# A change to a kernel

A Trainium2 kernel in Tile. Each change is traced through the code before it is run; then its result is given, and at the end why.

## The inputs

From the reference program:

~~~python
D_MODEL = 1024
BATCH = 1
SEQ = 256
DEPTH = 2
GRID_W = 64
HEAD_DIM = 64
POOL_WIDTH = D_MODEL // 4
POOL_WINDOWS = (2, 4, 8, 16)
POOL_GROUP = POOL_WIDTH // len(POOL_WINDOWS)
RWKV_WIDTH = D_MODEL // 4
RWKV_HEADS = RWKV_WIDTH // HEAD_DIM
DECAY_LORA = 32
AAA_LORA = 32
GATE_LORA = 64
GN_EPS = 64e-5
RWKV_IN = 3 * RWKV_WIDTH + 2 * DECAY_LORA + 2 * AAA_LORA + GATE_LORA
ATTN_WIDTH = D_MODEL // 2
ATTN_HEADS = ATTN_WIDTH // HEAD_DIM
ATTN_KV_HEADS = ATTN_HEADS // 4
ATTN_KV_WIDTH = ATTN_KV_HEADS * HEAD_DIM
Q_BLOCK = 128
ROPE_THETA = 10000.0
QK_EPS = 1e-6
IN_WIDTH = POOL_WIDTH + RWKV_IN + ATTN_WIDTH + 2 * ATTN_KV_WIDTH
N_GROUPS = 4
EXPERTS_PER_GROUP = 8
N_EXPERTS = N_GROUPS * EXPERTS_PER_GROUP
TOP_K = 2
EXPERT_HIDDEN = D_MODEL // 2
MOE_BLOCK = 256
DEEPNORM_ALPHA = float((2 * DEPTH) ** 0.25)
DEEPNORM_BETA = float((8 * DEPTH) ** -0.25)
LN_EPS = 1e-5
kernel_name = "hybrid_pool_rwkv7_axialgqa_hiermoe_encoder"
~~~

The reference program's inputs, by name, type and shape:

~~~text
x: float32 [1, 256, 1024]
w_in: float32 [2, 1024, 1984]
mu_prev: float32 [2, 960]
mu_next: float32 [2, 960]
pool_w: float32 [2, 4, 64, 64]
pool_scale: float32 [2, 256]
rw_w0: float32 [2, 2, 256]
rw_w_up: float32 [2, 2, 32, 256]
rw_a0: float32 [2, 2, 256]
rw_a_up: float32 [2, 2, 32, 256]
rw_g_up: float32 [2, 64, 256]
rw_k_k: float32 [2, 256]
rw_k_a: float32 [2, 256]
rw_r_k: float32 [2, 4, 64]
rw_gn_g: float32 [2, 256]
rw_gn_b: float32 [2, 256]
q_norm: float32 [2, 64]
k_norm: float32 [2, 64]
w_o: float32 [2, 1024, 1024]
ln1_g: float32 [2, 1024]
ln1_b: float32 [2, 1024]
router_group: float32 [2, 1024, 4]
router_group_b: float32 [2, 4]
router_expert: float32 [2, 1024, 32]
router_expert_b: float32 [2, 32]
exp_gate: float32 [2, 32, 1024, 512]
exp_up: float32 [2, 32, 1024, 512]
exp_down: float32 [2, 32, 512, 1024]
ln2_g: float32 [2, 1024]
ln2_b: float32 [2, 1024]
~~~

## The kernel

This version passes the check below. Parts that the changes do not touch are left out, as marked.

~~~python
import math
from contextlib import ExitStack
import concourse.bass as bass
import concourse.tile as tile
from concourse import mybir
from concourse._compat import with_exitstack
F32 = mybir.dt.float32
I32 = mybir.dt.int32
U32 = mybir.dt.uint32
AF = mybir.ActivationFunctionType
OP = mybir.AluOpType
AX = mybir.AxisListType
DEPTH = 2
T = 256
D = 1024
HD = 64
NE = 32
CH = 64
ALPHA = float((2 * DEPTH) ** 0.25)
KAPPA = math.exp(-0.5)
LN_EPS = 1e-5
GN_EPS = 64e-5
QK_EPS = 1e-6
NCP = 36
C_UP = NCP
C_GUP = C_UP + 512
C_PW = C_GUP + 256
C_RT = C_PW + 128
C_BR = C_RT + 320
C_LN = C_BR + 40 + 256
C_TOT = C_LN + 32
K_ID, K_BLK, K_TRI, K_AM = 0, 128, 256, 384
K_LN = K_AM + 256
K_L16 = K_LN + 32
K_I32 = K_L16 + 128
K_BM = K_I32 + 32
K_IOTA = K_BM + 2
K_COS = K_IOTA + 64
K_SIN = K_COS + 128
K_RC = K_SIN + 128
K_TOT = K_RC + 512
PLAN = [1, 0, 1, 1, 3, 0, 1, 2, 0, 0, 1, 1, 1, 2, 1, 0, 1, 1, 0, 0, 1, 2, 2, 0, 1, 2, 0, 2, 0, 0, 0, 0, 4, 0, 1, 2, 3, 1, 0, 1, 1, 0, 0, 4, 0, 0, 1, 0, 0, 2, 0, 1, 1, 1, 1, 1, 2, 0, 2, 3]
CUT = 0
RING = 4
RING2 = 3
SETS_SIG = "sigmoid_and_others"
SETS_EXP = "natural_log_exp_and_others"
SETS_SILU = "silu_and_others"
@with_exitstack
def tile_encoder(ctx: ExitStack, tc: tile.TileContext, x_tok, x_t, w_a0, w_a1, w_b0, w_b1, w_o,
                 cols, ln_rows, consts, e_gate, e_up, e_down, out):
    nc = tc.nc
    V, A, G, PE = nc.vector, nc.scalar, nc.gpsimd, nc.tensor
    PSUM = bass.MemoryType.PSUM
    cp = ctx.enter_context(tc.tile_pool(name="const", bufs=1))
    wp = ctx.enter_context(tc.tile_pool(name="ring", bufs=RING))
    xp = ctx.enter_context(tc.tile_pool(name="x", bufs=2))
    ctx.enter_context(tc.manual_schedule())
    def x8(name):
        return xp.tile([128, 2, D], F32, name=name, tag="x8", bufs=2)
    def x8t(name):
        return xp.tile([128, 8, T], F32, name=name, tag="x8", bufs=2)
    def ring(src, n=4096):
        w = wp.tile([128, 4096], F32, name="w", tag="w", bufs=RING)
        nc.sync.dma_start(out=w[:, :n], in_=src)
        return w[:, :n]
    def load_cols(l, eng=None):
        t_ = cp.tile([128, C_TOT], F32, name="ly", tag="ly", bufs=1)
        (eng or nc.sync).dma_start(out=t_, in_=cols[l])
        return t_
# ... lines 71 to 73 left out
    P = load_cols(0, nc.scalar)
    kc = cp.tile([128, K_TOT], F32, name="kc")
    wa1 = ring(w_a1[0])
    nc.scalar.dma_start(out=kc, in_=consts)
    x = x8("x")
    ident = kc[:, K_ID:K_ID + 128]
    blk = kc[:, K_BLK:K_BLK + 128]
    tri = kc[:, K_TRI:K_TRI + 128]
    amask = [kc[:, K_AM + 128 * d:K_AM + 128 * d + 128] for d in range(2)]
    lmask = kc[:, K_LN:K_LN + 32]
    m16 = [kc[:, K_L16 + 64 * d:K_L16 + 64 * d + 64] for d in range(2)]
    eye32 = kc[:, K_I32:K_I32 + 32]
    bsel = kc[:, K_BM:K_BM + 2]
    iota = kc[:, K_IOTA:K_IOTA + 64]
    cosc = kc[:, K_COS:K_COS + 128].rearrange("p (i d) -> p i d", i=2)
    sinc = kc[:, K_SIN:K_SIN + 128].rearrange("p (i d) -> p i d", i=2)
    rcnt = kc[:, K_RC:K_RC + 512].rearrange("p (j t) -> p j t", j=2)
    A.preload_act_table_set(SETS_SIG)
    zero = cp.tile([128, 512], mybir.dt.bfloat16, name="zero")
    G.memset(zero, 0.0)
    eps = cp.tile([128, 6], F32, name="eps")
    for n, v in enumerate((LN_EPS, GN_EPS, QK_EPS, 16.0 * math.log(2.0), -0.5, 1.0)):
        G.memset(eps[:, n:n + 1], v)
    smask = cp.tile([128, 512], F32, name="smask")
    G.memset(smask, 1.0)
    G.memset(smask.rearrange("p (c t) -> p c t", t=64)[:, :, 0:1], 0.0)
    ones = cp.tile([128, 128], F32, name="ones")
    G.memset(ones, 1.0)
    TTf = []
    for d in range(2):
        t_ = cp.tile([128, 8, 64], F32, name=f"TTf{d}")
        G.memset(t_, 0.0)
        TTf.append(t_)
    eye64 = cp.tile([128, 64], F32, name="eye64")
    lnc = cp.tile([128, 376], F32, name="lnc")
    lnc = {"rt": lnc[:, 0:320].rearrange("p (k e) -> p k e", k=8), "br": lnc[:, 320:360],
           "g2": lnc[:, 360:368], "b2": lnc[:, 368:376]}
    def clear(ps):
        PE.matmul(ps, lhsT=zero[:, 0:128], rhs=zero, start=True, stop=False, skip_group_check=True)
    def acc(ps, lhsT, rhs):
        PE.matmul(ps, lhsT=lhsT, rhs=rhs, start=False, stop=True, skip_group_check=True)
    def mm(ps, lhsT, rhs, start=True, stop=True, pos=None):
        if pos is None:
            PE.matmul(ps, lhsT=lhsT, rhs=rhs, start=start, stop=stop)
        else:
            PE.matmul(ps, lhsT=lhsT, rhs=rhs, start=start, stop=stop, tile_position=pos)
    def rsqrt_act(dst, src, bias, scale=1.0):
        A.activation(dst, src, AF.Ln, bias=bias, scale=scale)
        A.activation(dst, dst, AF.Exp, scale=-0.5)
    def half(h2):
        return slice(64 * h2, 64 * h2 + 64)
    def quad(q4):
        return slice(32 * q4, 32 * q4 + 32)
    def ln_core(pool, v, i):
        st = pool.tile([128, 2, 6], F32, name="lnst", tag="lnst", bufs=2)
        for h in range(2):
            V.bn_stats(st[:, h], v[:, i, 512 * h:512 * h + 512])
        mv = pool.tile([128, 5], F32, name="lnmv", tag="lnmv", bufs=2)
        V.bn_aggr(mv[:, 0:2], st)
        V.tensor_scalar(mv[:, 2:3], mv[:, 1:2], LN_EPS, None, op0=OP.add)
        G.tensor_tensor(mv[:, 3:4], mv[:, 2:3], eps[:, 4:5], op=OP.pow)
        V.scalar_tensor_tensor(mv[:, 4:5], mv[:, 0:1], -1.0, mv[:, 3:4], op0=OP.mult, op1=OP.mult)
        A.activation(v[:, i, 512:], v[:, i, 512:], AF.Identity, scale=mv[:, 3:4], bias=mv[:, 4:5])
        V.tensor_scalar(v[:, i, 0:512], v[:, i, 0:512], mv[:, 0:1], mv[:, 3:4], op0=OP.subtract, op1=OP.mult)
    def mixer(mix, pr, P, lnc, x, xT, wA0, wA1, wB0, wB1, wo):
        def s2(shape, name):
            return mix.tile(shape, F32, name=name, tag="r", bufs=16)
        def s4(shape, name):
            return mix.tile(shape, F32, name=name, tag="s4", bufs=6)
        def s1(shape, name):
            return mix.tile(shape, F32, name=name, tag="s1", bufs=6)
        def c2(shape, name):
            return mix.tile(shape, F32, name=name, tag="c2", bufs=6)
        def tiny(shape, name, bufs=1):
            return mix.tile(shape, F32, name=name, tag=name, bufs=bufs)
        def bank(name):
            return pr.tile([128, 512], F32, name=name, tag="r", bufs=5)
        def bankc(name):
            return pr.tile([128, 512], F32, name=name, tag="c", bufs=3)
        def col(n, rows=128):
            return P[0:rows, n:n + 1]
        def proj(bk, w, off, rows=128):
            ps = bk("pj")[0:rows, 0:256]
            for k in range(8):
                mm(ps, w[:, k, off:off + rows], xT[:, k], start=(k == 0), stop=(k == 7))
            return ps
        c0 = tiny([128, 8], "c0")
        kac = tiny([128, 2], "kac")
        def shift(ps, dst, m, rows=128):
            A.activation(dst, ps, AF.Copy, scale=c0[0:rows, m:m + 1])
            V.scalar_tensor_tensor(dst[:, 1:], ps[:, :T - 1], col(m, rows), dst[:, 1:], op0=OP.mult, op1=OP.add)
            V.scalar_tensor_tensor(dst[:, :T - 1], ps[:, 1:], col(8 + m, rows), dst[:, :T - 1],
                                   op0=OP.mult, op1=OP.add)
        ypl = tiny([128, 2, T], "ypl")
        oT = tiny([128, 4, T], "oT")
        def side():
            PW = T + 16
            dts = []
            for j in range(2):
                u = tiny([128, PW], "pu")
                G.memset(u[:, 0:8], 0.0)
                G.memset(u[:, PW - 8:PW], 0.0)
                ps = bankc("pj")[:, 0:256]
                for k in range(8):
                    mm(ps, wB0[:, k, 128 * j:128 * j + 128], xT[:, k], start=(k == 0), stop=(k == 7))
                    if k == 3:
                        yield
                A.copy(u[:, 8:8 + T], ps)
                sa = tiny([128, PW], "psa")
                sbb = tiny([128, PW], "psb")
                G.tensor_tensor(sa[:, 1:PW], u[:, 0:PW - 1], u[:, 1:PW], op=OP.add)
                if j == 0:
                    G.tensor_tensor(sbb[64:128, 8:8 + T], sa[64:128, 7:7 + T], sa[64:128, 9:9 + T], op=OP.add)
                    G.tensor_copy(sbb[0:64, 8:8 + T], sa[0:64, 8:8 + T])
                else:
                    G.tensor_tensor(sbb[:, 2:PW - 1], sa[:, 1:PW - 2], sa[:, 3:PW], op=OP.add)
                    G.tensor_tensor(sa[:, 4:PW - 3], sbb[:, 2:PW - 5], sbb[:, 6:PW - 1], op=OP.add)
                    G.tensor_tensor(sbb[64:128, 8:8 + T], sa[64:128, 4:4 + T], sa[64:128, 12:12 + T], op=OP.add)
                    G.tensor_copy(sbb[0:64, 8:8 + T], sa[0:64, 8:8 + T])
                dt_ = tiny([128, T], "pd", 2)
                G.tensor_tensor(dt_, sbb[:, 8:8 + T], rcnt[:, j], op=OP.mult)
                G.tensor_tensor(dt_, dt_, u[:, 8:8 + T], op=OP.subtract)
                dts.append(dt_)
                yield
            qn_b = P[:, C_BR + 40:C_BR + 40 + 256].rearrange("p (a d) -> p a d", a=4)
            def trig(tab, n, name):
                t_ = tiny([128, 2, 64], name)
                G.tensor_tensor(t_, tab, qn_b[:, n:n + 1].to_broadcast([128, 2, 64]), op=OP.mult)
                return t_
            gck, gsk, gcq, gsq = trig(cosc, 2, "gck"), trig(sinc, 3, "gsk"), trig(cosc, 0, "gcq"), trig(sinc, 1, "gsq")
            def rope(ps, nh, gc, gs, i, name):
                p4 = ps.rearrange("p (h d) -> p h d", h=nh)
                o = c2([128, nh, 64], name)
                t2 = c2([128, nh, 64], name + "t")
                V.tensor_tensor(o, p4, gc[:, i:i + 1].to_broadcast([128, nh, 64]), op=OP.mult)
                for hf in range(2):
                    V.tensor_tensor(t2[:, :, 32 * hf:32 * hf + 32], p4[:, :, 32 - 32 * hf:64 - 32 * hf],
                                    gs[:, i:i + 1, 32 * hf:32 * hf + 32].to_broadcast([128, nh, 32]), op=OP.mult)
                G.tensor_tensor(o, o, t2, op=OP.add)
                return o
            def rms(ps, nh, name):
                sq_ = c2([128, nh, 64], name + "q")
                A.activation(sq_.rearrange("p h d -> p (h d)"), ps, AF.Square)
                ss = tiny([128, nh], name + "s", 2)
                V.tensor_reduce(ss, sq_, axis=AX.X, op=OP.add)
                rsqrt_act(ss, ss, eps[:, 2:3], scale=1.0 / HD)
                return ss
# ... lines 221 to 237 left out
            def q_tr(i):
                pt = bankc("pqt")
                for a in range(4):
                    PE.transpose(pt[:, 128 * a:128 * a + 128], qrs[i][:, 128 * a:128 * a + 128], ident)
                A.copy(qT[:, :, 128 * i:128 * i + 128], pt.rearrange("p (a t) -> p a t", a=4))
            for i in range(2):
# ... lines 244 to 250 left out
                rq.append(r_)
                qrs.append(rope(ps, 8, gcq, gsq, i, "qr").rearrange("p h d -> p (h d)"))
                yield
                if i == 0:
                    pkt = bankc("pkt")
                    for n in range(2):
                        PE.transpose(pkt[:, 128 * n:128 * n + 128], krs[n].rearrange("p h d -> p (h d)"), ident)
                    A.copy(kT, pkt[:, 0:256])
                    yield
            for j in range(2):
                ps = bankc("pl")
                for g in range(2):
                    mm(ps[half(g), 0:T], P[half(g), C_PW + 64 * j:C_PW + 64 * j + 64], dts[j][half(g)])
                A.activation(ypl[:, j], ps[:, 0:T], AF.Copy, scale=col(34 + j))
            yield
            q_tr(0)
            yield
            q_tr(1)
            yield
            rt = P[:, C_RT:C_RT + 320].rearrange("p (k e) -> p k e", k=8)
            rtb = c2([128, 8, 40], "rtb")
            def lcol(m):
                return P[:, C_LN + 8 * m:C_LN + 8 * m + 8].rearrange("p (k e) -> p k e", e=1).to_broadcast([128, 8, 40])
            G.tensor_tensor(lnc["rt"], rt, lcol(0), op=OP.mult)
            G.tensor_tensor(rtb, rt, lcol(1), op=OP.mult)
# ... lines 276 to 296 left out
            def norm_t(pr_, sm):
                V.reciprocal(sm, sm)
                for i in range(2):
                    V.tensor_scalar(pr_[:, i], pr_[:, i], sm[:, i:i + 1], None, op0=OP.mult)
                pt = bankc("ptp").rearrange("p (s t) -> p s t", s=2)
                for s in range(2):
                    for i in range(2):
                        PE.transpose(pt[:, s, 128 * i:128 * i + 128], pr_[:, i, 128 * s:128 * s + 128], ident)
                pT = c2([128, 2, T], "pT")
                A.copy(pT, pt)
                return pT
            def pv(a, pts):
                po = bankc("po")
                for s in range(2):
                    for u in range(2):
                        mm(po[half(u), 0:T], Va[:, s, 64 * u:64 * u + 64], pts[u][:, s], start=(s == 0), stop=(s == 1))
                A.copy(oT[:, a], po[:, 0:T])
            yT = [ypl[:, 0], ypl[:, 1]] + [oT[:, a] for a in range(4)]
            sc, pts = [], []
            au = [(a, u) for a in range(4) for u in range(2)]
            for n in range(len(au) + 2):
                if n < len(au):
                    sc.append(scores(*au[n]))
                    yield
# ... lines 321 to 329 left out
            for i in range(2):
                for h in range(2):
                    ps = bankc("wo")
                    for k in range(6):
                        mm(ps, yT[k][:, 128 * i:128 * i + 128], wo[h][:, k], start=(k == 0), stop=(k == 5))
                        if k in (1, 3):
                            yield
                    o_ = x[:, i, 512 * h:512 * h + 512]
                    V.scalar_tensor_tensor(o_, o_, ALPHA, ps, op0=OP.mult, op1=OP.add)
                    yield
        gen = side()
        plan = iter(PLAN)
        def fill(n=None):
            for _ in range(next(plan, 0) if n is None else n):
                next(gen, None)
        V.tensor_scalar(c0, P[:, 0:8], -1.0, 1.0, op0=OP.mult, op1=OP.add)
        V.tensor_sub(c0, c0, P[:, 8:16])
        V.tensor_scalar(kac, P[:, 26:28], -1.0, 1.0, op0=OP.mult, op1=OP.add)
        wdad = s1([128, T], "wdad")
        shift(proj(bank, wA0, 0), wdad, 0)
        gd = s1([64, T], "gd")
        shift(proj(bank, wA0, 128, 64), gd, 1, 64)
        tw = s1([128, T], "tw")
        A.activation(tw[0:64], wdad[0:64], AF.Tanh)
        A.copy(tw[64:128], wdad[64:128])
        sgd = s1([64, T], "sgd")
        A.activation(sgd, gd, AF.Sigmoid)
        kf = s2([128, 2, T], "kf")
# ... lines 358 to 375 left out
        for j in range(2):
            mm(psg[:, j], P[0:64, C_GUP + 128 * j:C_GUP + 128 * j + 128], sgd)
        sq = s2([128, 512], "sq")
        kkf = kk.rearrange("p j t -> p (j t)")
        A.activation(sq, kkf, AF.Square)
        rf = s2([128, 2, T], "rf")
        vf = s2([128, 2, T], "vf")
        pr_ = [proj(bank, wA1, 128 * j) for j in range(2)]
        gg = s2([128, 2, T], "gg_s")
        A.copy(gg, psg)
        pss = bank("pss")
        mm(pss, blk, sq)
        A.preload_act_table_set(SETS_EXP)
        fill()
        rn = s2([128, 512], "rn")
        ss_ = s2([128, 512], "ss")
        pin, pex, pinv, pall = [], [], [], []
        for d in range(2):
            L = sga[d].rearrange("p j t -> p (j t)")
            if d == 0:
                V.tensor_tensor_scan(L, smask, L, 0.0, op0=OP.mult, op1=OP.add)
                V.tensor_scalar(ss_, pss, 1e-24, None, op0=OP.max)
            else:
                V.tensor_tensor_scan(L[:, ::-1], smask, L[:, ::-1], 0.0, op0=OP.mult, op1=OP.add)
            L3 = L.rearrange("p (c t) -> p c t", t=64)
            Pp = mix.tile([128, 8, 65], F32, name="Pp", tag="Pp", bufs=2)
            o = 1 - d
            G.memset(Pp[:, :, 64 * d:64 * d + 1], 1.0)
            A.activation(Pp[:, :, o:o + 64], L3, AF.Exp, scale=-KAPPA)
            Pi = s2([128, 2, T], "Pi")
            A.activation(Pi.rearrange("p j t -> p (j t)"), L, AF.Exp, scale=KAPPA)
# ... lines 407 to 410 left out
            pa = tiny([128, 8], f"pall{d}")
            G.tensor_copy(pa, Pp[:, :, 64 * (1 - d)])
            pall.append(pa.rearrange("p (j c) -> p j c", j=2))
            pin.append(Pp[:, :, o:o + 64])
            pex.append(Pp[:, :, d:d + 64])
            pinv.append(Pi)
        for j in range(2):
            shift(pr_[j], rf[:, j], 4 + j)
        V.scalar_tensor_tensor(sq, sq, -0.5, ss_, op0=OP.mult, op1=OP.mult)
        V.scalar_tensor_tensor(rn, sq, 1.5, rn, op0=OP.add, op1=OP.mult)
# ... lines 421 to 423 left out
        ZR = [s4([128, 2, 2, T], "zr") for d in range(2)]
        Bt, Kt, khl = [], [], []
        for d in range(2):
            a = sga[2 + d]
            kh = s2([128, 2, T], "kh")
            for j in range(2):
                V.tensor_scalar(kh[:, j], a[:, j], col(26 + j), kac[:, j:j + 1], op0=OP.mult, op1=OP.add)
            V.tensor_tensor(ZR[d][:, 0].rearrange(ch4, t=64), kk.rearrange(ch4, t=64), pex[d], op=OP.mult)
            V.tensor_mul(a, kk, a)
            V.tensor_mul(a, a, pinv[d])
            Bt.append(a)
            G.tensor_tensor(ZR[d][:, 1].rearrange(ch4, t=64), rf.rearrange(ch4, t=64), pin[d], op=OP.mult)
            khl.append(kh)
        for d in range(2):
            G.tensor_tensor(khl[d], khl[d], kf, op=OP.mult)
            kt = s2([128, 2, T], "kt")
            G.tensor_tensor(kt, khl[d], pinv[d], op=OP.mult)
            Kt.append(kt)
        pv_ = [proj(bank, wA1, 256 + 128 * j) for j in range(2)]
        for j in range(2):
            shift(pv_[j], vf[:, j], 6 + j)
        fill()
        khs = khl[0]
        G.tensor_tensor(khs, khs, khl[1], op=OP.add)
        G.tensor_tensor(khs, khs, rf, op=OP.mult)
        for j in range(2):
            G.tensor_scalar(khs[:, j], khs[:, j], col(28 + j), None, op0=OP.mult)
        bon = s2([128, 512], "bon")
        def q_of(q):
            return q // 4, (q // 2) % 2, q % 2
        xc = s2([128, 2, 2, 4, 32], "xc")
        lm = lmask.rearrange("p (q t) -> p q t", q=1).to_broadcast([128, 4, 32])
        for d in range(2):
            for hh in range(2):
                ps = bank("lp")[:, 0:128].rearrange("p (q t) -> p q t", q=4)
                for q in range(4):
                    jh, i = q // 2, q % 2
                    for qd in range(4):
                        t0 = 128 * i + 32 * qd
                        z = ZR[d][half(hh), 0, jh, t0:t0 + 32]
                        b = Bt[d][half(hh), jh, t0:t0 + 32]
                        mm(ps[quad(qd), q], z if d == 0 else b, b if d == 0 else z, pos=(64 * hh, 32 * qd))
                V.tensor_tensor(xc[:, d, hh], ps, lm, op=OP.mult)
                fill()
        lo = s2([128, 16, 2, 16], "lo")
        V.transpose(lo.rearrange("p s b r -> p s (b r)"),
                    xc.rearrange("p d h q (b s) -> p s b (d h q)", b=2))
        Tl, nMp = tiny([128, 272], "Tl"), tiny([128, 272], "nMp")
        def rc(t_):
            return t_[:, 0:256].rearrange("p (r c) -> p c r", c=16)
        V.tensor_tensor(rc(nMp), lo[:, :, 0], lo[:, :, 1], op=OP.add)
        V.tensor_tensor(rc(Tl), lo[:, :, 0], lo[:, :, 1], op=OP.add)
        V.memset(Tl.rearrange("p (a b) -> p a b", b=17)[:, :, 0:1], 1.0)
        def blkv(t_, m, lo_r, lo_c):
            n = 8 // m
            v_ = t_.rearrange("p (n e) -> p n e", n=n)[:, :, 16 * lo_r:16 * (lo_r + m)]
            return v_.rearrange("p n (r c) -> p n r c", c=16)[:, :, :, lo_c:lo_c + m]
        def lane_steps():
            for m in (2, 4, 8):
                n = 8 // m
                X = tiny([128, 64], "lx")[:, 0:n * m * m].rearrange("p (n i j) -> p n i j", n=n, i=m)
# ... lines 485 to 502 left out
        def chunk_prod(src, d, hh, at):
            ps = bank("ap").rearrange("p (q t) -> p q t", q=4)
            for q in range(4):
                jh, i = q // 2, q % 2
                for par in range(2):
                    t0 = 128 * i + 64 * par
                    mm(ps[half(par), q].rearrange("p (a t) -> p a t", a=2), src[half(hh), jh, t0:t0 + 64],
                       ZR[d][half(hh), :, jh, t0:t0 + 64])
            V.tensor_tensor(at[:, hh].rearrange("p q a t -> p q (a t)"), ps, mb[d], op=OP.mult)
        def to_tok(view, name):
            ps = bank("tk").rearrange("p (i n) -> p i n", i=2)
            for j in range(2):
                for i in range(2):
                    PE.transpose(ps[:, i, 128 * j:128 * j + 128], view(j, i), ident)
            o = s2([128, 2, 256], name)
            A.copy(o, ps)
            return o
        fill()
        for d in range(2):
            at = s4([128, 2, 4, 2, 64], "ATb")
            for hh in range(2):
                next(lanes, None)
                chunk_prod(Bt[d], d, hh, at)
                fill()
            ATb[d] = at.rearrange("p h q a t -> p (h q) a t")
        Vn = to_tok(lambda j, i: vf[:, j, 128 * i:128 * i + 128], "Vn")
        fill()
        psb = bank("psb")
        mm(psb, blk, khs.rearrange("p j t -> p (j t)"))
        next(lanes, None)
        Zn, Bn, Kn = [], [], []
        for d in range(2):
            Zn.append(to_tok(lambda j, i: ZR[d][:, 0, j, 128 * i:128 * i + 128], "Zn"))
            fill()
            Bn.append(to_tok(lambda j, i: Bt[d][:, j, 128 * i:128 * i + 128], "Bn"))
            fill()
        next(lanes, None)
        Tp = s2([128, 16, 2, 16], "Tp")
        for b in range(2):
            V.tensor_scalar(Tp[:, :, b], rc(Tl), bsel[:, b:b + 1], None, op0=OP.mult)
        TA = s2([128, 16, 2, 16], "TA")
        TB = s2([128, 16, 2, 16], "TB")
        V.transpose(TA.rearrange("p q b c -> p c b q"), Tp.rearrange("p c b r -> p c (b r)"))
        V.transpose(TB.rearrange("p q b c -> p c b q"), Tp.rearrange("p c b r -> p r b c"))
        TA = TA.rearrange("p q b c -> p q (b c)")
        TB = TB.rearrange("p q b c -> p q (b c)")
        TNc = [TA[:, 0:8], TB[:, 8:16]]
        TTc = [TB[:, 0:8], TA[:, 8:16]]
        V.tensor_mul(bon, psb, vf.rearrange("p j t -> p (j t)"))
        def nat(tile_, q, par):
            hh, jh, i = q_of(q)
            return tile_[half(par), i, 128 * jh + 64 * hh:128 * jh + 64 * hh + 64]
        def bank8(name):
            return bank(name).rearrange("p (q t) -> p q t", q=8)
        def b8(ap, n=64):
            return ap.rearrange("p (q t) -> p q t", q=1).to_broadcast([128, 8, n])
        AT16 = []
        for d in range(2):
            t_ = s2([128, 8, 64], "AT16")
            G.tensor_tensor(t_, ATb[d][:, :, 0], b8(m16[d]), op=OP.mult)
            AT16.append(t_)
        for d in range(2):
            at = s4([128, 2, 4, 2, 64], "ATk")
            for hh in range(2):
                chunk_prod(Kt[d], d, hh, at)
                fill()
            ATk[d] = at.rearrange("p h q a t -> p (h q) a t")
            Kn.append(to_tok(lambda j, i: Kt[d][:, j, 128 * i:128 * i + 128], "Kn"))
            fill()
        def bank32(name):
            return bank(name)[:, 0:256].rearrange("p (q t) -> p q t", q=8)
        def each32(ps, lhs, rhs):
            for q in range(8):
                for qd in range(4):
                    mm(ps[quad(qd), q], lhs(q, qd), rhs(q, qd), pos=(32 * qd, 32 * qd))
        Xk, IX, TN, X1 = [], [], [], []
        for d in range(2):
            ps = bank32("i1")
            each32(ps, lambda q, qd: AT16[d][quad(qd), q, 32 * (qd % 2):32 * (qd % 2) + 32],
                   lambda q, qd: TNc[d][quad(qd), q])
            t_ = s1([128, 8, 32], "IX")
            V.tensor_tensor(t_, b8(eye32, 32), ps, op=OP.subtract)
            IX.append(t_)
            fill()
        for d in range(2):
            psn = bank32("i2")
            each32(psn, lambda q, qd: TTc[d][quad(qd), q], lambda q, qd: IX[d][quad(qd), q])
            t_ = s1([128, 8, 32], "TN")
            V.tensor_copy(t_, psn)
            TN.append(t_)
            fill()
        for d in range(2):
            pst = bank32("i3")
# ... lines 596 to 612 left out
        for d in range(2):
            ps = bank8("xk")
            for q in range(8):
                for par in range(2):
                    mm(ps[half(par), q], ATk[d][half(par), q, 0], nat(Vn, q, par))
            xk = s2([128, 8, 64], "Xk")
            A.copy(xk, ps)
            Xk.append(xk)
            fill()
        for d in range(2):
            ps = bank32("i5")
            for q in range(8):
                for par in range(2):
                    sq_, tq_ = 2 * par + d, 2 * par + 1 - d
                    mm(ps[quad(sq_), q], X1[d][quad(tq_), q], TTf[d][quad(tq_), q, 32 * (1 - d):32 * (1 - d) + 32],
                       pos=(32 * tq_, 32 * sq_))
            for par in range(2):
                sq_ = 2 * par + d
                A.activation(TTf[d][quad(sq_), :, 32 * (1 - d):32 * (1 - d) + 32], ps[quad(sq_)], AF.Copy, scale=-1.0)
            fill()
        Gn, W2, HT, St = [], [], [], []
        for d in range(2):
            ps = bank8("gn")
            for q in range(8):
                for par in range(2):
                    mm(ps[half(par), q], TTf[d][half(par), q], nat(Zn[d], q, par))
            gn = s2([128, 8, 64], "Gn")
            A.copy(gn, ps)
            Gn.append(gn)
            fill()
        for d in range(2):
            ps = bank8("w2")
            for q in range(8):
                for par in range(2):
                    mm(ps[half(par), q], TTf[d][half(par), q], Xk[d][half(par), q])
            w2 = s2([128, 8, 64], "W2")
            A.activation(w2, ps, AF.Copy, scale=-1.0)
            W2.append(w2)
            fill()
        order = [[0, 1, 2, 3], [3, 2, 1, 0]]
        IN, PJ = [], []
        for d in range(2):
            HT.append(s2([128, 2, 4, 64], "HT"))
            IN.append(s1([128, 2, 2, 64], "IN"))
            PJ.append(s2([128, 2, 4, 64], "PJ"))
        for d in range(2):
            for par in range(2):
                nn = 1 if par else 2
                cs = [2 * i + par for i in range(2) if 2 * i + par != order[d][0]]
                p1 = bank("nh").rearrange("p (j c t) -> p j c t", j=2, t=64)
                for c in cs:
                    for jh in range(2):
                        for hh in range(2):
                            q = 4 * hh + 2 * jh + c // 2
                            mm(p1[half(hh), jh, c // 2], Gn[d][half(par), q], ATb[d][half(par), q, 1])
                            if c == nn:
                                mm(p1[half(hh), jh, 2], Gn[d][half(par), q], nat(Bn[d], q, par))
                for c in cs:
                    V.tensor_tensor(HT[d][:, :, c], ZR[d][:, 1, :, 64 * c:64 * c + 64], p1[:, :, c // 2],
                                    op=OP.subtract)
                V.tensor_tensor(IN[d][:, :, par],
                                eye64.rearrange("p (j t) -> p j t", j=1).to_broadcast([128, 2, 64]),
                                p1[:, :, 2], op=OP.subtract)
                fill()
        for d in range(2):
            for par in range(2):
# ... lines 679 to 681 left out
                for c in js:
                    for jh in range(2):
                        for hh in range(2):
                            q = 4 * hh + 2 * jh + c // 2
                            acc(p2[half(hh), jh, c // 2], nat(Kn[d], q, par), nat(Vn, q, par))
                            acc(p2[half(hh), jh, c // 2], nat(Bn[d], q, par), W2[d][half(par), q])
                for c in js:
# ... lines 689 to 692 left out
        def chain(s):
            for d in range(2):
                c = order[d][s]
                ps = bank("st").rearrange("p (j t) -> p j t", t=64)
                for jh in range(2):
                    for hh in range(2):
                        mm(ps[half(hh), jh], IN[d][half(hh), jh, c % 2], St[d][c][half(hh), jh])
                sn = tiny([128, 2, 64], "Sn", 4)
                for jh in range(2):
                    V.scalar_tensor_tensor(sn[:, jh], ps[:, jh], pall[d][:, jh, c:c + 1], PJ[d][:, jh, c],
                                           op0=OP.mult, op1=OP.add)
                St[d][order[d][s + 1]] = sn
        wkv = s2([128, 2, 4, 64], "wkv")
        def local_out(par):
            p1 = bank("ya").rearrange("p (j i t) -> p j i t", j=2, t=64)
            clear(p1.rearrange("p j c t -> p (j c t)"))
            for d in range(2):
                for jh in range(2):
                    for i in range(2):
                        for hh in range(2):
                            q = 4 * hh + 2 * jh + i
                            acc(p1[half(hh), jh, i], nat(Vn, q, par), ATk[d][half(par), q, 1])
                            acc(p1[half(hh), jh, i], W2[d][half(par), q], ATb[d][half(par), q, 1])
            A.copy(wkv.rearrange("p j (i r) t -> p j i r t", r=2)[:, :, :, par], p1[:, :, 0:2])
# ... lines 717 to 762 left out
    def experts(mo, pm, l, lnc, xh):
        def s2(shape, name, bufs=1):
            return mo.tile(shape, F32, name=name, tag=name, bufs=bufs)
        def tiny(shape, name, dt=F32, bufs=1):
            return mo.tile(shape, dt, name=name, tag=name, bufs=bufs)
        def bank(name, tag="a"):
            return pm.tile([128, 512], F32, name=name, tag=tag, bufs=2)
        nload = [0]
        def load(src):
            n = nload[0] % (RING + RING2)
            nload[0] += 1
            if RING - 2 <= n < RING - 2 + RING2:
                w = mo.tile([128, 4096], F32, name="w2", tag="w2", bufs=RING2)
                nc.sync.dma_start(out=w, in_=src)
                return w
            return ring(src)
        NPAIR = NE // 2
        def load_pair(p):
            g = [load(e_gate[l, 2 * p + a]).rearrange("p (k n) -> p k n", k=8) for a in range(2)]
            u = [load(e_up[l, 2 * p + a]).rearrange("p (k n) -> p k n", k=8) for a in range(2)]
            dn = [load(e_down[l, 2 * p + a]).rearrange("p (k n) -> p k n", k=4) for a in range(2)]
            return g, u, dn
        def load_ln(n):
            gb = []
            for m in range(2):
                b = s2([128, D], "lnb", 2)
                nc.sync.dma_start(out=b[0:1], in_=ln_rows[l, n + m:n + m + 1, :])
                gb.append(b)
            return gb
        def spread_ln(gb):
            for b in gb:
                G.partition_broadcast(b, b[0:1])
# ... lines 795 to 797 left out
        slot = tiny([128, 2, NE], "slot")
# ... lines 799 to 891 left out
            def bc(ap):
                return ap.rearrange("p i (a s) -> p i a s", s=1).to_broadcast([128, 2, 2, 64])
# ... lines 894 to 910 left out
        def gate_up(xg, wg, wu):
            ps_g, ps_u = bank("pg", "gu"), bank("pu", "gu")
            for ps, w in ((ps_g, wg), (ps_u, wu)):
                for k in range(8):
                    wk_ = [w(a, k) for a in range(2)]
                    for a in range(2):
                        mm(ps[half(a)], xg[:, k, 64 * a:64 * a + 64], wk_[a], start=(k == 0), stop=(k == 7))
            h_ = s2([128, 512], "h")
            A.activation(h_, ps_g, AF.Silu)
            V.tensor_mul(h_, h_, ps_u)
            return h_
# ... lines 922 to 937 left out
        def combine(oht, y):
            for i in range(2):
                for hf in range(2):
                    ps = bank("pc", "c")
                    mm(ps, oht[:, 128 * i:128 * i + 128], y[:, 512 * hf:512 * hf + 512])
                    o_ = xr[:, i, 512 * hf:512 * hf + 512]
                    V.tensor_add(o_, o_, ps)
        def pair_sl(p):
            return slot[:, :, 2 * p:2 * p + 2], gate[:, :, 2 * p:2 * p + 2]
# ... lines 947 to 957 left out
                        def wt(src, a, lo, ncol=512):
                            t_ = s2([128, D], "lnb", 2)[:, 0:ncol]
                            v_ = src[l].rearrange("(q a) p n -> a q p n", a=2)[a]
                            v_ = v_[bass.ds(pi, 1)].rearrange("o p n -> (o p) n")
                            nc.sync.dma_start(out=t_, in_=v_[:, lo:lo + ncol])
                            return t_
# ... lines 964 to 1036 left out
    def mixer_weights(l, a0, a1):
        w = [a0, a1, ring(w_b0[l]), ring(w_b1[l])]
        w = [t_.rearrange("p (k n) -> p k n", k=8) for t_ in w]
        return w + [[ring(w_o[l, h]).rearrange("p (k n) -> p k n", k=8) for h in range(2)]]
# ... lines 1041 to 1044 left out
    for l in range(DEPTH):
        with tc.tile_pool(name=f"mix{l}", bufs=1) as mix, tc.tile_pool(name=f"pr{l}", bufs=1, space=PSUM) as pr:
# ... lines 1047 to 1049 left out
        with tc.tile_pool(name=f"moe{l}", bufs=1) as mo, tc.tile_pool(name=f"pm{l}", bufs=1, space=PSUM) as pm:
# ... lines 1051 to 1055 left out
def _consts():
    import numpy as np
    f = np.float32
    k = np.zeros((128, K_TOT), f)
    p = np.arange(128)
    s = p % 64
    k[:, K_ID:K_ID + 128] = np.eye(128)
    k[:, K_BLK:K_BLK + 128] = (p[:, None] // 64) == (p[None] // 64)
    k[:, K_TRI:K_TRI + 128] = p[:, None] < p[None]
    t = np.arange(64)
    for d in range(2):
        gt = (t[None] > s[:, None]) if d == 0 else (t[None] < s[:, None])
        ge = (t[None] >= s[:, None]) if d == 0 else (t[None] <= s[:, None])
        k[:, K_AM + 128 * d:K_AM + 128 * d + 64] = gt
        k[:, K_AM + 128 * d + 64:K_AM + 128 * d + 128] = ge
        same = (s[:, None] // 32) == (t[None] // 32)
        hs, ht = (s[:, None] // 16) % 2, (t[None] // 16) % 2
        k[:, K_L16 + 64 * d:K_L16 + 64 * d + 64] = same & (hs == d) & (ht == 1 - d)
    a, b = (p % 32)[:, None], np.arange(32)[None]
    k[:, K_LN:K_LN + 32] = -((a > b) & (a // 16 == b // 16)).astype(f)
    k[:, K_I32:K_I32 + 32] = a == b
    k[:, K_BM] = (p // 16) % 2 == 0
    k[:, K_BM + 1] = (p // 16) % 2 == 1
    k[:, K_IOTA:K_IOTA + 64] = np.arange(1, 65)
    tok = np.arange(T)
    half = HD // 2
    inv = (f(10000.0) ** (-np.arange(0, half, 2, dtype=f) / f(half))).astype(f)
    ar = (tok // 64).astype(f)[:, None] * inv
    ac = (tok % 64).astype(f)[:, None] * inv
    ang = np.concatenate([ar, ac, ar, ac], -1).astype(f)
    cos, sin = np.cos(ang).astype(f), np.sin(ang).astype(f)
    sin[:, 0:32] *= -1
    k[:, K_COS:K_COS + 128] = cos.reshape(2, 128, 64).transpose(1, 0, 2).reshape(128, 128)
    k[:, K_SIN:K_SIN + 128] = sin.reshape(2, 128, 64).transpose(1, 0, 2).reshape(128, 128)
    rc = np.zeros((256, T), f)
    for g, w in enumerate((2, 4, 8, 16)):
        lo, hi = np.clip(tok - w // 2, 0, T), np.clip(tok + w - w // 2, 0, T)
        rc[64 * g:64 * g + 64] = f(1.0) / (hi - lo).astype(f)
    k[:, K_RC:K_RC + 512] = rc.reshape(2, 128, T).transpose(1, 0, 2).reshape(128, 512)
    return k
def _layout(inp):
    import numpy as np
    f = np.float32
    g = {n: np.asarray(v) for n, v in inp.items()}
    L = DEPTH
    hp = np.r_[0:16, 32:48, 16:32, 48:64]
# ... lines 1102 to 1106 left out
    at = 256 + 960
# ... lines 1108 to 1110 left out
    def win(c):
        return np.ascontiguousarray(g["w_in"][:, :, c].reshape(L, 128, 8 * len(c)))
# ... lines 1113 to 1128 left out
    def two(o, a):
        c[:, :, o:o + 2] = a.reshape(L, 2, 128).transpose(0, 2, 1)
# ... lines 1131 to 1142 left out
    c[:, 0:64, C_GUP:C_GUP + 256] = g["rw_g_up"]
    c[:, :, C_PW:C_PW + 128] = g["pool_w"].reshape(L, 2, 128, 64).transpose(0, 2, 1, 3).reshape(L, 128, 128)
    rt = np.concatenate([g["router_group"], np.zeros((L, D, 4), f), g["router_expert"]], -1)
    c[:, :, C_RT:C_RT + 320] = rt.reshape(L, 128, 320)
    br = np.concatenate([g["router_group_b"], np.full((L, 4), -1e30, f), g["router_expert_b"], g["q_norm"][:, hp],
                         g["q_norm"][:, hr], g["k_norm"][:, hp], g["k_norm"][:, hr]], -1)
    c[:, :, C_BR:C_BR + 296] = br[:, None]
    for m, name in enumerate(("ln1_g", "ln1_b", "ln2_g", "ln2_b")):
        c[:, :, C_LN + 8 * m:C_LN + 8 * m + 8] = g[name].reshape(L, 128, 8)
    d["cols"] = c
    d["ln_rows"] = np.ascontiguousarray(np.stack([g["ln1_g"], g["ln1_b"], g["ln2_g"], g["ln2_b"]], 1))
    d["consts"] = _consts()
    d["e_gate"] = g["exp_gate"].reshape(L, NE, 128, 4096)
    d["e_up"] = g["exp_up"].reshape(L, NE, 128, 4096)
    d["e_down"] = g["exp_down"].reshape(L, NE, 128, 4096)
    return d
def kernel(**inputs):
    import numpy as np
    import concourse.bacc as _bacc
    from concourse.bass_utils import run_bass_kernel_spmd as _run
    nc = _bacc.Bacc("TRN2", target_bir_lowering=False, num_devices=1)
    arrays, args = {}, []
    for name, a in _layout(inputs).items():
        arrays[f"in_{name}_dram"] = a
        args.append(nc.dram_tensor(f"in_{name}_dram", a.shape, F32, kind="ExternalInput").ap())
    o = nc.dram_tensor("out_0_dram", (1, T, D), F32, kind="ExternalOutput").ap()
# ... lines 1169 to 1174 left out
~~~

## The check

Each version is built for the chip and then run in the instruction-level simulator with its race detector on. The run must end, and the outputs must be finite and agree with the reference within bounds. A version can fail by a data race, a semaphore race, a deadlock, NaN or inf, wrong values, a read of memory that it has not written, or a refusal by the build. The simulator fills memory that was never written with NaN and refuses most reads of bytes that still belong to an earlier tile. Tile gives a tile its slot at its first write; tiles of one tag take their slots in the order in which the code first writes them, while other ready work may be reordered; a deadlock over slots is found when the kernel is built.

## Change 1, to the kernel above

~~~diff
--- before.py
+++ after.py
@@ -37,18 +37,17 @@
 K_IOTA = K_BM + 2
 K_COS = K_IOTA + 64
 K_SIN = K_COS + 128
-K_RC = K_SIN + 128
-K_TOT = K_RC + 512
+K_TOT = K_SIN + 128
 PLAN = [1, 0, 1, 1, 3, 0, 1, 2, 0, 0, 1, 1, 1, 2, 1, 0, 1, 1, 0, 0, 1, 2, 2, 0, 1, 2, 0, 2, 0, 0, 0, 0, 4, 0, 1, 2, 3, 1, 0, 1, 1, 0, 0, 4, 0, 0, 1, 0, 0, 2, 0, 1, 1, 1, 1, 1, 2, 0, 2, 3]
 CUT = 0
-RING = 4
+RING = 5
 RING2 = 3
 SETS_SIG = "sigmoid_and_others"
 SETS_EXP = "natural_log_exp_and_others"
 SETS_SILU = "silu_and_others"
 @with_exitstack
 def tile_encoder(ctx: ExitStack, tc: tile.TileContext, x_tok, x_t, w_a0, w_a1, w_b0, w_b1, w_o,
-                 cols, ln_rows, consts, e_gate, e_up, e_down, out):
+                 cols, ln_rows, consts, rcnt, e_gate, e_up, e_down, out):
     nc = tc.nc
     V, A, G, PE = nc.vector, nc.scalar, nc.gpsimd, nc.tensor
     PSUM = bass.MemoryType.PSUM
@@ -87,23 +86,14 @@
     iota = kc[:, K_IOTA:K_IOTA + 64]
     cosc = kc[:, K_COS:K_COS + 128].rearrange("p (i d) -> p i d", i=2)
     sinc = kc[:, K_SIN:K_SIN + 128].rearrange("p (i d) -> p i d", i=2)
-    rcnt = kc[:, K_RC:K_RC + 512].rearrange("p (j t) -> p j t", j=2)
     A.preload_act_table_set(SETS_SIG)
     zero = cp.tile([128, 512], mybir.dt.bfloat16, name="zero")
     G.memset(zero, 0.0)
     eps = cp.tile([128, 6], F32, name="eps")
     for n, v in enumerate((LN_EPS, GN_EPS, QK_EPS, 16.0 * math.log(2.0), -0.5, 1.0)):
         G.memset(eps[:, n:n + 1], v)
-    smask = cp.tile([128, 512], F32, name="smask")
-    G.memset(smask, 1.0)
-    G.memset(smask.rearrange("p (c t) -> p c t", t=64)[:, :, 0:1], 0.0)
     ones = cp.tile([128, 128], F32, name="ones")
     G.memset(ones, 1.0)
-    TTf = []
-    for d in range(2):
-        t_ = cp.tile([128, 8, 64], F32, name=f"TTf{d}")
-        G.memset(t_, 0.0)
-        TTf.append(t_)
     eye64 = cp.tile([128, 64], F32, name="eye64")
     lnc = cp.tile([128, 376], F32, name="lnc")
     lnc = {"rt": lnc[:, 0:320].rearrange("p (k e) -> p k e", k=8), "br": lnc[:, 320:360],
@@ -137,11 +127,11 @@
         V.tensor_scalar(v[:, i, 0:512], v[:, i, 0:512], mv[:, 0:1], mv[:, 3:4], op0=OP.subtract, op1=OP.mult)
     def mixer(mix, pr, P, lnc, x, xT, wA0, wA1, wB0, wB1, wo):
         def s2(shape, name):
-            return mix.tile(shape, F32, name=name, tag="r", bufs=16)
+            return mix.tile(shape, F32, name=name, tag="r", bufs=11)
         def s4(shape, name):
             return mix.tile(shape, F32, name=name, tag="s4", bufs=6)
         def s1(shape, name):
-            return mix.tile(shape, F32, name=name, tag="s1", bufs=6)
+            return mix.tile(shape, F32, name=name, tag="s1", bufs=3)
         def c2(shape, name):
             return mix.tile(shape, F32, name=name, tag="c2", bufs=6)
         def tiny(shape, name, bufs=1):
@@ -165,12 +155,12 @@
             V.scalar_tensor_tensor(dst[:, :T - 1], ps[:, 1:], col(8 + m, rows), dst[:, :T - 1],
                                    op0=OP.mult, op1=OP.add)
         ypl = tiny([128, 2, T], "ypl")
-        oT = tiny([128, 4, T], "oT")
         def side():
             PW = T + 16
-            dts = []
+            rcn = c2([128, 2, T], "rcn")
+            nc.scalar.dma_start(out=rcn, in_=rcnt)
             for j in range(2):
-                u = tiny([128, PW], "pu")
+                u = c2([128, PW], "pu")
                 G.memset(u[:, 0:8], 0.0)
                 G.memset(u[:, PW - 8:PW], 0.0)
                 ps = bankc("pj")[:, 0:256]
@@ -179,8 +169,8 @@
                     if k == 3:
                         yield
                 A.copy(u[:, 8:8 + T], ps)
-                sa = tiny([128, PW], "psa")
-                sbb = tiny([128, PW], "psb")
+                sa = c2([128, PW], "psa")
+                sbb = c2([128, PW], "psb")
                 G.tensor_tensor(sa[:, 1:PW], u[:, 0:PW - 1], u[:, 1:PW], op=OP.add)
                 if j == 0:
                     G.tensor_tensor(sbb[64:128, 8:8 + T], sa[64:128, 7:7 + T], sa[64:128, 9:9 + T], op=OP.add)
@@ -190,10 +180,9 @@
                     G.tensor_tensor(sa[:, 4:PW - 3], sbb[:, 2:PW - 5], sbb[:, 6:PW - 1], op=OP.add)
                     G.tensor_tensor(sbb[64:128, 8:8 + T], sa[64:128, 4:4 + T], sa[64:128, 12:12 + T], op=OP.add)
                     G.tensor_copy(sbb[0:64, 8:8 + T], sa[0:64, 8:8 + T])
-                dt_ = tiny([128, T], "pd", 2)
-                G.tensor_tensor(dt_, sbb[:, 8:8 + T], rcnt[:, j], op=OP.mult)
+                dt_ = ypl[:, j]
+                G.tensor_tensor(dt_, sbb[:, 8:8 + T], rcn[:, j], op=OP.mult)
                 G.tensor_tensor(dt_, dt_, u[:, 8:8 + T], op=OP.subtract)
-                dts.append(dt_)
                 yield
             qn_b = P[:, C_BR + 40:C_BR + 40 + 256].rearrange("p (a d) -> p a d", a=4)
             def trig(tab, n, name):
@@ -260,7 +249,7 @@
             for j in range(2):
                 ps = bankc("pl")
                 for g in range(2):
-                    mm(ps[half(g), 0:T], P[half(g), C_PW + 64 * j:C_PW + 64 * j + 64], dts[j][half(g)])
+                    mm(ps[half(g), 0:T], P[half(g), C_PW + 64 * j:C_PW + 64 * j + 64], ypl[half(g), j])
                 A.activation(ypl[:, j], ps[:, 0:T], AF.Copy, scale=col(34 + j))
             yield
             q_tr(0)
@@ -310,8 +299,8 @@
                 for s in range(2):
                     for u in range(2):
                         mm(po[half(u), 0:T], Va[:, s, 64 * u:64 * u + 64], pts[u][:, s], start=(s == 0), stop=(s == 1))
-                A.copy(oT[:, a], po[:, 0:T])
-            yT = [ypl[:, 0], ypl[:, 1]] + [oT[:, a] for a in range(4)]
+                A.copy(qT[:, a], po[:, 0:T])
+            yT = [ypl[:, 0], ypl[:, 1]] + [qT[:, a] for a in range(4)]
             sc, pts = [], []
             au = [(a, u) for a in range(4) for u in range(2)]
             for n in range(len(au) + 2):
@@ -342,6 +331,9 @@
         def fill(n=None):
             for _ in range(next(plan, 0) if n is None else n):
                 next(gen, None)
+        smask = s2([128, 512], "smask")
+        G.memset(smask, 1.0)
+        G.memset(smask.rearrange("p (c t) -> p c t", t=64)[:, :, 0:1], 0.0)
         V.tensor_scalar(c0, P[:, 0:8], -1.0, 1.0, op0=OP.mult, op1=OP.add)
         V.tensor_sub(c0, c0, P[:, 8:16])
         V.tensor_scalar(kac, P[:, 26:28], -1.0, 1.0, op0=OP.mult, op1=OP.add)
@@ -392,12 +384,12 @@
         pin, pex, pinv, pall = [], [], [], []
         for d in range(2):
             L = sga[d].rearrange("p j t -> p (j t)")
+            L3 = L.rearrange("p (c t) -> p c t", t=64)
             if d == 0:
                 V.tensor_tensor_scan(L, smask, L, 0.0, op0=OP.mult, op1=OP.add)
                 V.tensor_scalar(ss_, pss, 1e-24, None, op0=OP.max)
             else:
                 V.tensor_tensor_scan(L[:, ::-1], smask, L[:, ::-1], 0.0, op0=OP.mult, op1=OP.add)
-            L3 = L.rearrange("p (c t) -> p c t", t=64)
             Pp = mix.tile([128, 8, 65], F32, name="Pp", tag="Pp", bufs=2)
             o = 1 - d
             G.memset(Pp[:, :, 64 * d:64 * d + 1], 1.0)
@@ -576,6 +568,9 @@
                 for qd in range(4):
                     mm(ps[quad(qd), q], lhs(q, qd), rhs(q, qd), pos=(32 * qd, 32 * qd))
         Xk, IX, TN, X1 = [], [], [], []
+        late = x8("late").rearrange("p i (h q t) -> p i h q t", h=2, t=64)
+        TTf = [late[:, 0, d] for d in range(2)]
+        G.memset(late[:, 0], 0.0)
         for d in range(2):
             ps = bank32("i1")
             each32(ps, lambda q, qd: AT16[d][quad(qd), q, 32 * (qd % 2):32 * (qd % 2) + 32],
@@ -636,7 +631,7 @@
             for q in range(8):
                 for par in range(2):
                     mm(ps[half(par), q], TTf[d][half(par), q], nat(Zn[d], q, par))
-            gn = s2([128, 8, 64], "Gn")
+            gn = late[:, 1, d]
             A.copy(gn, ps)
             Gn.append(gn)
             fill()
@@ -1091,8 +1086,7 @@
     for g, w in enumerate((2, 4, 8, 16)):
         lo, hi = np.clip(tok - w // 2, 0, T), np.clip(tok + w - w // 2, 0, T)
         rc[64 * g:64 * g + 64] = f(1.0) / (hi - lo).astype(f)
-    k[:, K_RC:K_RC + 512] = rc.reshape(2, 128, T).transpose(1, 0, 2).reshape(128, 512)
-    return k
+    return k, np.ascontiguousarray(rc.reshape(2, 128, T).transpose(1, 0, 2))
 def _layout(inp):
     import numpy as np
     f = np.float32
@@ -1151,7 +1145,7 @@
         c[:, :, C_LN + 8 * m:C_LN + 8 * m + 8] = g[name].reshape(L, 128, 8)
     d["cols"] = c
     d["ln_rows"] = np.ascontiguousarray(np.stack([g["ln1_g"], g["ln1_b"], g["ln2_g"], g["ln2_b"]], 1))
-    d["consts"] = _consts()
+    d["consts"], d["rcnt"] = _consts()
     d["e_gate"] = g["exp_gate"].reshape(L, NE, 128, 4096)
     d["e_up"] = g["exp_up"].reshape(L, NE, 128, 4096)
     d["e_down"] = g["exp_down"].reshape(L, NE, 128, 4096)
~~~

### Trace

1. The diff, hunk by hunk.
- Constants: `K_RC` removed, `K_TOT` shrinks by 512 columns; `RING` 4 to 5 (tag "w"); new argument `rcnt`.
- Const pool: the `rcnt` view, `smask` and `TTf0/1` removed.
- Tag "r" (SBUF, `s2`) bufs 16 to 11; tag "s1" bufs 6 to 3.
- `oT` and `dts` removed; `rcn` is a new "c2" tile loaded by DMA; `u`, `sa`, `sbb` move into "c2" (bufs 6).
- `dt_` becomes `ypl[:, j]`; the "pl" matmul reads `ypl`.
- `pv` writes `qT[:, a]`; `yT` reads `qT`.
- `smask` becomes the first "r" tile of the mixer.
- `L3` view moved up.
- `late` is a new "x8" tile (bufs 2) holding `TTf` and `Gn`.
- `_consts` returns `rc` separately; `_layout` adds `d["rcnt"]` after `consts`.

2. Arguments. Dictionary order ends `cols, ln_rows, consts, rcnt, e_gate`, the same as the signature. `rc` has shape (128, 2, 256), as has `rcn`; both fp32, so the ACT-queue DMA casts nothing.

3. Tag "s1", 3 slots, start of the mixer. First writes in code order: `wdad` (1), `gd` (2), `tw` (3), `sgd` (4). `sgd` needs one of the three released. `wdad` is read by `A.activation(tw[0:64], wdad[0:64], AF.Tanh)` and `A.copy(tw[64:128], wdad[64:128])`, both before `A.activation(sgd, gd, AF.Sigmoid)`. Lines 358 to 375 are left out, so a later reader of `wdad` cannot be checked; the printed lines free its slot in time.

4. Tag "s1", the inverse stage. `IX[0]`, `IX[1]` are written in the "i1" loop; slot three may still hold `sgd`, whose printed reader is the `psg` matmul far earlier, so it is free. `TN[0]` takes slot three. `TN[1]` is written by `V.tensor_copy(t_, psn)` and needs a release. Is `IX[0]` finished? Its printed reader is `each32(psn, ..., IX[d][quad(qd), q])` at d = 0. The "i3" loop and the writing of `X1` lie in lines 596 to 612, left out. Whether `IX` is read again there bears on this tag; the printed lines do not settle it. `IN[0]`, `IN[1]` come later and need two slots, which fits.

5. Tag "r", 11 slots: count of live tiles at each first write, from printed lines. `smask` is read last by the two scans. `kf` is read last by `G.tensor_tensor(khl[d], khl[d], kf, op=OP.mult)`. `kk` and the four `sga` tiles are allocated in lines left out, so their tags are not printed; two counts are kept, low (none in "r") and high (`kk` and all four `sga` in "r").

6. At the `Pi` writes: `smask`, `kf`, `sq`, `gg`, `ss_`, `Pi0`, then `Pi1`; `rn` is first written in lines 407 to 410 or later. Low count 8 with `rn`. High count 13: `sga[0]` is done after its two Exp activations and `smask` after the second scan, which gives back two, but `rf` and `rn` still have to enter while `kf`, `kk`, `sq`, `gg`, `ss_`, `Pi0`, `Pi1`, `sga[2]`, `sga[3]` are held: 11, exactly at the limit. This stage rests on unprinted tags.

7. The stage from `xc` on, printed tiles. `gg` is written by `A.copy(gg, psg)`; no printed line reads it before line 717, so its reader is in the tail. `vf` lives until `V.tensor_mul(bon, psb, vf...)`. `Kt0`, `Kt1` live until `chunk_prod(Kt[d], ...)` and the `Kn` transposes. `khs` lives until `mm(psb, blk, khs...)`. `xc` is released after the transpose into `lo`, `lo` after the two adds. Then `Vn`, `Zn0`, `Bn0`, `Zn1`, `Bn1` enter. Held at the write of `Tp`: `gg`, `vf`, `Kt0`, `Kt1`, `Vn`, `Zn0`, `Bn0`, `Zn1`, `Bn1` = 9, `Tp` = 10, `TA` = 11. `TB` is the twelfth. `V.transpose(TB..., Tp...)` reads `Tp`, so `Tp` cannot give its slot. `TA` is read by "i1" and "i2", later.

8. Can another tile be released ahead of `TB` by reordering ready work? `vf` is released only after `bon` is written, and `bon` is an "r" tile first written after `TB`. `Kt0` is released after `chunk_prod` and the PE transposes inside `to_tok`. Those write PSUM tiles and an "s4" tile, not "r", so `Kt0` could finish if they are hoisted: `ap` twice, `tk` once, within 5 banks alongside `psb`, which waits for `bon`. So `TB` alone does not prove a cycle; the count continues with `Kt0`, `Kt1` freed early, their `tk` banks held until `Kn` gets a slot.

9. With both `Kt` freed: `gg`, `vf`, `Vn`, `Zn0`, `Zn1`, `Bn0`, `Bn1`, `Tp`, `TA`, `TB` = 10. `Tp` leaves: 9. `bon` enters, `vf` leaves: 9. `AT16[0]`, `AT16[1]`: 11. Next first write in "r" is `Kn0`, from `A.copy(o, ps)`. A release needs `AT16[0]` read by the "i1" matmuls, into PSUM tag "r". Banks of that tag are first written in code order: `psb`, four `tk`, `ap`, `ap`, `tk` (Kn0), `ap`, `ap`, `tk` (Kn1), `i1`. Two banks held, three free: "i1" can run, and frees `AT16[0]`, then `AT16[1]`. `Kn0`, `Kn1` enter: 11 again.

10. Held now: `gg`, `bon`, `Vn`, `Zn0`, `Zn1`, `Bn0`, `Bn1`, `TA`, `TB`, `Kn0`, `Kn1`. `TA`, `TB` leave after "i2"/"i3". `Xk0`, `Xk1` take these: 11. `Zn0`, `Zn1` leave at "gn", which writes `late`. `W2[0]`, `W2[1]` enter, `Xk` leave: 9. `HT0`, `HT1`: 11 (`gg`, `bon`, `Vn`, `Bn0/1`, `Kn0/1`, `W2` twice, `HT` twice). `PJ[0]` is then first written from `p2`. `Kn0` is released after both `par` trips of its `acc` matmuls; these can run ahead into two banks, so `PJ0`, then `PJ1`, replace `Kn0`, `Kn1`: 11. `Bn0`, `Bn1` also leave there, so `wkv` finds room. Every point from step 7 sits at the limit and passes only with far hoisting and with no unprinted "r" tile live. `ctx.enter_context(tc.manual_schedule())` is in force; in written order, `TB` on VectorE precedes the `chunk_prod(Kt...)` line `V.tensor_tensor(at[:, hh]...)` and the "s4" tile it needs. `s4` holds `ZR` twice and `ATb` twice, plus `sga` if tagged there, which leaves little room for a hoist.

11. Tag "c2", 6 slots: `rcn`, `u`, `sa`, `sbb` at j = 0; at j = 1 `u`, `sa` fill six, and `sbb` takes a slot of j = 0, whose readers finished in the two `dt_` lines. This closes.

12. In-place uses. `ypl[:, j]` is written by GpSimd, read by the "pl" matmul, then overwritten from PSUM: tracked on one tile. `qT[:, a]` is overwritten in `pv` after the scores of head group a; `scores` is left out. `late[:, 0]` is cleared whole; `late[:, 1, d]` is written by `A.copy(gn, ps)` before its reads. `late` needs the slot of `xT`, as `x` is held to the "wo" adds; its last readers are the projections, some in `side`, paced by `fill`.

13. Space. Ring +16 KiB per partition; freed: const 2 + 2 + 4, "r" 10, "s1" 3, `oT` 4, `pu/psa/psb` about 3, `pd` 2 in the mixer. The experts phase gains a net 8 KiB; its total cannot be formed from the printed lines, so a refusal for space stays possible.

14. Weighing. The "r" tag needs twelve live tiles at `TB` in written order, with eleven slots, and stays at the limit through steps 9 and 10; "s1" at 3 adds a second unsettled point. A slot deadlock found at build is the forecast. A space refusal in the experts pool ranks second.

Verdict before the run: it deadlocks (chance of passing: 10 in 100).

### Result

The version deadlocked.

~~~text
DeadlockException: Deadlock detected!
Tile AT16_644 (needed by I-645, InstTensorTensor from kernel.py::554) is waiting for a slot of tag 'r' of pool 'mix0' (bufs=11); all of that tag's slots are held by AT16_642, Bn_611, Bn_627, TA_637, TB_638, Vn_569, Zn_597, Zn_620, bon_333, gg_s_225, kt_291.
If the tiles on a line above must be live at the same time, raise bufs= for their tag or give some of them another tag.
  line 1164, in kernel: with tile.TileContext(nc) as tc:
~~~

## Trying a fix

The `AT16` write at `kernel.py::554` finds all 11 slots of tag "r" held: `AT16_642`, two `Bn`, two `Zn`, `Vn`, `TA`, `TB`, `bon`, `gg`, `kt_291`. `TB` did get a slot; step 9 went wrong by counting both `kt` tiles as free. The line that set it off is `tag="r", bufs=11`. In written order both `kt` are live when the two `AT16` enter: 9 + 2 + 2 = 13. `Kn` replaces `kt`, so 13 stays. At the first `PJ` write the count is 12: `gg`, `bon`, `Vn`, two each of `Bn`, `Kn`, `W2`, `HT`, and `PJ[0]`. A repair has to supply 13 slots; one more would only move the wait. Tag "s1" may be short too: with `IX` likely read again by "i3" in left-out lines, two `IX` and two `TN` take four slots in written order, not three.

~~~diff
--- before.py
+++ after.py
@@ -128,9 +128,9 @@
     def mixer(mix, pr, P, lnc, x, xT, wA0, wA1, wB0, wB1, wo):
         def s2(shape, name):
-            return mix.tile(shape, F32, name=name, tag="r", bufs=11)
+            return mix.tile(shape, F32, name=name, tag="r", bufs=13)
         def s4(shape, name):
             return mix.tile(shape, F32, name=name, tag="s4", bufs=6)
         def s1(shape, name):
-            return mix.tile(shape, F32, name=name, tag="s1", bufs=3)
+            return mix.tile(shape, F32, name=name, tag="s1", bufs=4)
         def c2(shape, name):
             return mix.tile(shape, F32, name=name, tag="c2", bufs=6)
~~~

Thirteen "r" slots cover both counted peaks in written order without hoisting, and four "s1" slots hold both `IX` and both `TN`. The patch adds 5 KiB per partition to the mixer, where the change freed about 30 KiB against 16 KiB for the ring, so space should hold. Remaining risks are unprinted tiles in the tail, `late` waiting for `xT` if a side projection still reads it, and the experts pool. A pass is more likely than not. Chance of passing: 69 in 100.

The patched version passed the check.

The run confirms that thirteen "r" slots with four "s1" slots cure the deadlock for the check; the patched version was not run on a chip. The patch gives back two of the five "r" slots cut and one of the three "s1" slots. "A repair has to supply 13 slots" is too strong: fewer live tiles would serve. "One more would only move the wait" was not run. The "s1" edit guessed at left-out lines and was not tested alone.

## Why change 1 failed

A tile holds its slot from first write to last access, and one tag's tiles are first written in code order; the code and the message bear this out. So a release that lies behind a waiting first write helps only if its readers can run ahead. One `kt` was released ahead and the other was not; the message does not name what held it back. Before the change, 16 slots exceeded the counted peak of 13.

On a chip. The build stops while the instructions are being ordered, so no program exists and nothing reaches a chip.

The trace in hindsight. The right tag, a wrong tile: the tally of step 7 was sound, but the wait fell on the second `AT16`, not `TB`. Step 9, "With both `Kt` freed", is false for this run, and so is its conclusion that "i1" can run and free `AT16[0]`: the counts of step 10 were never reached. Step 14's count of twelve live tiles at `TB` holds in written order, but `TB` got its slot, as step 8 allowed. Its "stays at the limit through steps 9 and 10" is false: it rests on both `Kt` being freed early, and in written order the count rises to 13. Step 10's "Every point from step 7 sits at the limit" is false by its own count, which falls to 9 when the `Xk` tiles leave. Step 10's remark on written order is true of the code, but that order did not keep both `kt` tiles: one was freed early. Steps 3, 4, 6 and 12 rested on left-out lines. The patched version passed, so step 13's doubt about space is settled even with more slots; whether three "s1" slots would do stays open.

To carry over. When a change cuts `bufs` of a shared tag, list the tiles of that tag live at every first write, and treat a count that fits only if later readers are hoisted as unproven until each hoisted reader is shown free to run, its own slots included.
